# A change to a kernel

A Trainium2 kernel in Tile. Each change is traced through the code before it is run; then its result is given, and at the end why.

## The inputs

From the reference program:

~~~python
D_MODEL = 1024
BATCH = 1
SEQ = 256
DEPTH = 2
GRID_W = 64
CTX_LEN = 256
D_FF = 2816
N_MOD = 9
EPS = 1e-6
NEG = -1e30
SSM_WIDTH = 384
SSM_GROUP = 16
SSM_GROUPS = SSM_WIDTH // SSM_GROUP
SSM_STATE = 64
DT_MIN = 1e-3
DT_MAX = 1e-1
HEAD_DIM = 64
GQA_HEADS = 8
GQA_KV_HEADS = 2
GQA_WIDTH = GQA_HEADS * HEAD_DIM
GQA_KV_WIDTH = GQA_KV_HEADS * HEAD_DIM
WINDOW = 128
Q_BLOCK = 128
ROPE_THETA = 10000.0
NA_HEADS = 8
NA_WIDTH = NA_HEADS * HEAD_DIM
NA_ROWS_MAX = 8
NA_COLS = 16
N_BRANCH = 3
IN_SPLITS = (SSM_WIDTH, GQA_WIDTH, GQA_KV_WIDTH, GQA_KV_WIDTH, NA_WIDTH, NA_WIDTH, NA_WIDTH, N_BRANCH * D_MODEL)
N_IN = SSM_WIDTH + GQA_WIDTH + 2 * GQA_KV_WIDTH + 3 * NA_WIDTH + N_BRANCH * D_MODEL
kernel_name = "hybrid_s5_swa_natten_prefix_dit_block"
_drawn_inputs = setup_inputs
def setup_inputs(seed: int = 0) -> dict:
    key = jax.random.key(seed)
    ks = iter(jax.random.split(key, 40))
    f32 = jnp.float32
    def nrm(shape, s):
        return jax.random.normal(next(ks), shape, f32) * s
    D, F, G, P, I = D_MODEL, D_FF, SSM_GROUPS, SSM_STATE, SSM_GROUP
    return {
        'x': nrm((BATCH, SEQ, D), 1.0),
        'c': nrm((BATCH, D), 1.0),
        'ctx': nrm((BATCH, CTX_LEN, D), 1.0),
        'c_ctx': nrm((D,), 1.0),
        'w_ada': nrm((DEPTH, D, N_MOD * D), 0.5 * D ** -0.5),
        'b_ada': nrm((DEPTH, N_MOD * D), 0.02),
        'norm_g': 1.0 + nrm((DEPTH, 3, D), 0.02),
        'ffn1_wg': nrm((DEPTH, D, F), D ** -0.5),
        'ffn1_wu': nrm((DEPTH, D, F), D ** -0.5),
        'ffn1_wd': nrm((DEPTH, F, D), F ** -0.5),
        'ffn2_wg': nrm((DEPTH, D, F), D ** -0.5),
        'ffn2_wu': nrm((DEPTH, D, F), D ** -0.5),
        'ffn2_wd': nrm((DEPTH, F, D), F ** -0.5),
        'w_in': nrm((DEPTH, D, N_IN), D ** -0.5),
        'ssm_a_re': -0.5 + nrm((DEPTH, 2, G, P), 0.01),
        'ssm_a_im': math.pi * jnp.arange(P, dtype=f32) + nrm((DEPTH, 2, G, P), 0.01),
        'ssm_log_dt': jax.random.uniform(next(ks), (DEPTH, 2, G), f32, math.log(DT_MIN), math.log(DT_MAX)),
        'ssm_b_re': nrm((DEPTH, 2, G, P, I), (2 * I) ** -0.5),
        'ssm_b_im': nrm((DEPTH, 2, G, P, I), (2 * I) ** -0.5),
        'ssm_c_re': nrm((DEPTH, 2, G, I, P), P ** -0.5),
        'ssm_c_im': nrm((DEPTH, 2, G, I, P), P ** -0.5),
        'ssm_d': nrm((DEPTH, SSM_WIDTH), 1.0),
        'ssm_w_glu': nrm((DEPTH, SSM_WIDTH, SSM_WIDTH), SSM_WIDTH ** -0.5),
        'gqa_sink': nrm((DEPTH, GQA_HEADS), 0.5),
        'na_rpb': nrm((DEPTH, NA_HEADS, 2 * NA_ROWS_MAX - 1, 2 * NA_COLS - 1), 0.1),
        'w_p_ssm': nrm((DEPTH, SSM_WIDTH, D), SSM_WIDTH ** -0.5),
        'w_p_gqa': nrm((DEPTH, GQA_WIDTH, D), GQA_WIDTH ** -0.5),
        'w_p_na': nrm((DEPTH, NA_WIDTH, D), NA_WIDTH ** -0.5),
        'w_out': nrm((DEPTH, D, D), D ** -0.5),
        'final_g': 1.0 + nrm((D,), 0.02),
    }
def setup_inputs(seed=0):
    import zlib
    import numpy as np
    out = dict(_drawn_inputs(seed))
    spreads = {}
    factors = {'b_ada': 2.851,
     'norm_g': 8.0,
     'ssm_a_re': 64.0,
     'ssm_a_im': 35.792,
     'ssm_log_dt': 38.616,
     'ssm_b_re': 48.28,
     'ssm_b_im': 46.72,
     'ssm_c_re': 48.032,
     'ssm_c_im': 48.248,
     'gqa_sink': 8.0,
     'na_rpb': 8.0,
     'final_g': 8.576}
    for name, (base, spread) in spreads.items():
        noise = np.random.default_rng([zlib.crc32(name.encode()), seed]).standard_normal(out[name].shape)
        drawn = base * np.exp(spread * noise) if base else spread * noise
        out[name] = __import__('jax').numpy.asarray(drawn.astype(out[name].dtype))
    for name, factor in factors.items():
        out[name] = (out[name] * factor).astype(out[name].dtype)
    return out
~~~

## The kernel

This version passes the check below. Parts that the changes do not touch are left out, as marked.

~~~python
import math
from contextlib import ExitStack
import numpy as np
import concourse.bass as bass
import concourse.tile as tile
from concourse import mybir
from concourse.masks import make_identity
F32 = mybir.dt.float32
F32R = mybir.dt.float32r
I32 = mybir.dt.int32
AF = mybir.ActivationFunctionType
ALU = mybir.AluOpType
AX = mybir.AxisListType
PSUM = bass.MemoryType.PSUM
D, T, L, HALF = 1024, 512, 2, 256
KC = 8
NF = 22
NEG = -1e30
G, SG, NG, SP = 24, 16, 8, 64
CH_U, CH_GK, CH_GV, CH_GQ, CH_NK, CH_NV, CH_NQ, CH_GATE = 0, 3, 4, 5, 9, 13, 17, 21
NCHUNK = 45
def body(tc, A):
    nc = tc.nc
    V, S, PE = nc.vector, nc.scalar, nc.tensor
    es = ExitStack()
    per = es.enter_context(tc.tile_pool(name="per", bufs=1))
    wp = es.enter_context(tc.tile_pool(name="wp", bufs=3))
    npool = es.enter_context(tc.tile_pool(name="np", bufs=2))
    pm = es.enter_context(tc.tile_pool(name="pm", bufs=3, space=PSUM))
    X = per.tile([128, KC, T], F32, name="X")
    Hh = per.tile([128, KC, T], F32R, name="Hh")
    Hl = per.tile([128, KC, T], F32R, name="Hl")
    ident = per.tile([128, 128], F32, name="ident")
    ones = per.tile([128, 1], F32, name="ones")
    zeros = per.tile([1, 1], F32, name="zeros")
    ng = per.tile([128, L, 3, KC], F32, name="ng")
    fg = per.tile([128, KC], F32, name="fg")
    mod = per.tile([128, L, 72, 2], F32, name="mod")
    bada = per.tile([128, L, 72], F32, name="bada")
    coef = per.tile([128, L, 3, 2, KC, 2], F32, name="coef")
    rope = per.tile([128, 2, HALF], F32, name="rope")
    mask = per.tile([128, 2, 128], F32, name="mask")
    sink = per.tile([128, L * 8], F32, name="sink")
    nsink = per.tile([128, L * 8], F32, name="nsink")
    lam = {n: per.tile([128, L * 2 * G], F32, name="lam_" + n) for n in ("re", "im", "cr", "ci", "ec", "es", "r", "r8")}
    sgn = per.tile([128, 2], F32, name="sgn")
    sd = per.tile([128, L, 3], F32, name="sd")
    sel = per.tile([128, SG], F32, name="sel")
    warm = per.tile([1, 1], F32, name="warm")
# ... lines 50 to 53 left out
    def bank(name):
        return pm.tile([128, T], F32, name=name, tag="mm")
    nbank = [bank]
    def norms_in(pool, tag):
        nbank[0] = (lambda name: pool.tile([128, T], F32, name=name, tag=tag)) if pool else bank
    def wload(src, n, pool=None, tag=""):
        raw = wp.tile([128, 1024], F32, name="raw", tag="raw")
        nc.sync.dma_start(raw[:, :n], src)
        hi = (pool or wp).tile([128, 1024], F32R, name="whi", tag="whi" + tag)
        S.activation(hi[:, :n], raw[:, :n], AF.Copy)
        lo = (pool or wp).tile([128, 1024], F32R, name="wlo", tag="wlo" + tag)
        anchor[0] = V.tensor_sub(lo[:, :n], raw[:, :n], hi[:, :n].bitcast(F32)).ins
        return hi, lo
    def mm3(out, wh, wl, ah, al, first, last):
        PE.matmul(out, wh, ah, start=first, stop=False)
        PE.matmul(out, wh, al, start=False, stop=False)
        pe_anchor[0] = PE.matmul(out, wl, ah, start=False, stop=last).ins
    def split(hi, lo, x, scale=1.0):
        S.activation(hi, x, AF.Copy, scale=scale)
        if scale == 1.0:
            r = V.tensor_sub(lo, x, hi.bitcast(F32))
        else:
            r = V.scalar_tensor_tensor(lo, x, scale, hi.bitcast(F32), op0=ALU.mult, op1=ALU.subtract)
        return r.ins
    def stream(s):
        return slice(HALF * s, HALF * s + HALF)
    sums = [None, None]
    def norm_sum(s):
        cs = stream(s)
        acc = npool.tile([128, HALF], F32, name="nacc", tag="nacc")
        for k in range(KC):
            if k == 0:
                S.activation(acc, X[:, 0, cs], AF.Square)
            else:
                sq = npool.tile([128, HALF], F32, name="nsq", tag="nsq")
                sums[0] = S.activation(sq, X[:, k, cs], AF.Square).ins
                sums[1] = V.tensor_add(acc, acc, sq).ins
        return acc
    def norm_total(acc):
        ps, n = nbank[0]("nps"), acc.shape[1] // 128
        for j in range(n):
            PE.matmul(ps[:, j:j + 1], acc[:, 128 * j:128 * j + 128], ones, start=True, stop=True)
        return ps[:, :n]
    def norm_rsqrt(ps):
        n = ps.shape[1]
        nt = npool.tile([128, 4, 4], F32, name="nt", tag="nt")
# ... lines 100 to 102 left out
        V.tensor_scalar(yi, x.bitcast(I32), 1, None, op0=ALU.arith_shift_right)
# ... lines 104 to 107 left out
        V.scalar_tensor_tensor(y, q, 5.0, y, op0=ALU.add, op1=ALU.mult)
# ... lines 109 to 113 left out
    def norm_spread(y):
        R = nbank[0]("nR")
        for j in range(y.shape[1]):
            PE.matmul(R[:, 128 * j:128 * j + 128], y[:, j:j + 1].to_broadcast([128, 128]), ident, start=True, stop=True)
        return R
    def norm(l, i, s, per=KC):
        with tc.issue_after(pe_anchor[0]):
            y = norm_rsqrt(norm_total(norm_sum(s)))
        yield
        with tc.issue_after(pe_anchor[0]):
            R = norm_spread(y)
        for k in range(KC):
            norm_apply(l, i, s, k, R[:, :HALF])
            if k % per == per - 1:
                yield
    def norm_apply(l, i, s, k, R):
        cs = stream(s)
        h = npool.tile([128, HALF], F32, name="nh", tag="nh", bufs=3)
        ca, cb = coef[:, l, i, 0, k, s:s + 1], mod[:, l, 24 * i + k, s:s + 1]
        V.scalar_tensor_tensor(h, X[:, k, cs], ca, R, op0=ALU.mult, op1=ALU.mult)
        S.activation(Hh[:, k, cs], h, AF.Identity, bias=cb)
        anchor[0] = V.scalar_tensor_tensor(Hl[:, k, cs], h, cb, Hh[:, k, cs].bitcast(F32), op0=ALU.add, op1=ALU.subtract).ins
    def evac_x(m, ps, l, i, c0, c1):
        for s in range(c0 // HALF, c1 // HALF):
            a, b = HALF * s, HALF * s + HALF
            V.scalar_tensor_tensor(X[:, m, a:b], ps[:, a - c0:b - c0], coef[:, l, i, 1, m, s:s + 1], X[:, m, a:b],
                                   op0=ALU.mult, op1=ALU.add)
    sdr = tc.dram_tile([2, D], F32, name="sdr")
    def load_rows(sb):
        for s in range(2):
            nc.sync.dma_start(sb[:, s], sdr[s].partition_broadcast(128))
    def ada_chunk(raw, sb, junk, l, j):
        nc.sync.dma_start(raw, A["ada"][l, j])
        for s in range(2):
            V.scalar_tensor_tensor(junk, raw, 1.0, sb[:, s], op0=ALU.mult, op1=ALU.mult,
                                   accum_out=mod[:, l, j, s:s + 1])
    def ada_work(ap, jp, sb, js):
        for l, j in js:
            raw = ap.tile([128, D], F32, name="araw", tag="araw", bufs=3)
            junk = jp.tile([128, D], F32, name="ajunk", tag="ajunk", bufs=1)
            ada_chunk(raw, sb, junk, l, j)
            if j % 8 == 7:
                ada_bias(l, j // 8)
            yield 2.4
    def ada_bias(l, m, k0=0, k1=8, src=None):
        n = k1 - k0
        sl = mod[:, l, 8 * m + k0:8 * m + k1]
        V.tensor_add(sl, sl if src is None else src, bada[:, l, 8 * m + k0:8 * m + k1].unsqueeze(2).to_broadcast([128, n, 2]))
        i = m // 3
        if m % 3 == 1:
            V.scalar_tensor_tensor(coef[:, l, i, 0, k0:k1], sl, 1.0, ng[:, l, i, k0:k1].unsqueeze(2).to_broadcast([128, n, 2]),
                                   op0=ALU.add, op1=ALU.mult)
        if m % 3 == 2:
            V.tensor_scalar(coef[:, l, i, 1, k0:k1], sl, 0.5, None, op0=ALU.mult)
    class Filler:
        def __init__(self, gens, rate):
            self.gens, self.rate, self.credit = [[g, 0] for g in gens], rate, 0.0
        def advance(self, e):
            with tc.issue_after(anchor[0]), tc.issue_after(pe_anchor[0]):
                cost = next(e[0], None)
            if cost is None:
                self.gens.remove(e)
                return 0.0
            e[1] = max(0, -cost)
            return max(0.0, cost)
        def __call__(self, us):
            self.credit = min(self.credit + us * self.rate, 3.0)
            for e in self.gens:
                e[1] -= 1
            while self.credit > 0:
                e = next((e for e in self.gens if e[1] <= 0), None)
                if e is None:
                    return
                self.credit -= self.advance(e)
        def finish(self, *gens):
            for e in list(self.gens):
                while e in self.gens and (not gens or e[0] in gens):
                    self.advance(e)
    def mid_tile(tp, j):
        return tp.tile([128, T], F32R, name="mid", tag=("mh", "ml")[j], bufs=11)
    def mid_tiles(tp):
        return mid_tile(tp, 0), mid_tile(tp, 1)
    def gate_up(tp, mid, pg, pu, a, b):
        N = b - a
        g = tp.tile([128, T], F32, name="gact", tag="gact", bufs=2)
        S.activation(g[:, :N], pg[:, :N], AF.Silu)
        V.tensor_mul(g[:, :N], g[:, :N], pu[:, :N])
        split(mid[0][:, a:b], mid[1][:, a:b], g[:, :N])
    def mm_k(ps, w, k, a, b):
        c = slice(128 * k, 128 * k + 128)
        mm3(ps, w[0][:, c], w[1][:, c], Hh[:, k, a:b], Hl[:, k, a:b], k == 0, k == KC - 1)
    def by_stream(srcs, lat_norm, hook=lambda us: None):
        units = []
        for src in srcs:
# ... lines 208 to 213 left out
        for ps, w in units:
# ... lines 215 to 218 left out
    def ffn_start(tp):
        mids = {}
        with tc.tile_pool(name="st", bufs=1) as st, tc.tile_pool(name="stp", bufs=1, space=PSUM) as stp:
            cT = st.tile([128, KC, 2], F32, name="cT")
            nc.scalar.dma_start(cT, A["cT"])
            pick = st.tile([128, 2], F32, name="pick")
            nc.scalar.dma_start(pick, A["pick"])
            sT = st.tile([128, KC, 32], F32, name="sT")
# ... lines 227 to 237 left out
            for k in range(KC):
                if k < 2:
                    for j in range(2):
                        w = wload(A["up"][0, 0, k, j], 1024, st, f"{k}{j}")
                        units.append((stp.tile([128, T], F32, name="pgu", tag=f"pgu{k}{j}"), w))
# ... lines 243 to 249 left out
                rows = st.tile([128, 2, 128], F32, name="rows", tag="rows", bufs=2)
                S.copy(rows, pr[:, :256].rearrange("p (m c) -> p m c", m=2))
                R = R or norm_spread(norm_rsqrt(norm_total(acc)))
                pt = stp.tile([128, 2, 2], F32, name="pmod", tag="pmod")
# ... lines 254 to 266 left out
            for s in range(2):
                row = wp.tile([128, D], F32, name="row", tag="raw")
# ... lines 269 to 272 left out
    def ffn(tp, l, n, streams, hook, mids=None, before=None, then=None):
        i = 2 * n
        both = len(streams) == 2
        c0 = HALF * streams[0]
        early = []
        def unit(f, j):
            w, ps = early.pop() if early else wload(A["up"][l, n, f, j], 1024), bank("pgu")
            for k in range(KC):
                mm_k(ps[:, :T - c0], w, k, c0, T)
            hook(0.01 * (T - c0))
            return ps
        def up(f, *done):
            mids[f] = mid_tiles(tp)
            pg, pu = [*done, *(unit(f, j) for j in range(len(done), 2))]
            gate_up(tp, mids[f], pg, pu, c0, T)
        def down(half, a, b, between=None):
            N = b - a
# ... lines 290 to 334 left out
    def discretize(tp):
        n = L * 2 * G
        room = [tp.tile([128, 10, n], F32, name=f"dz{i}", tag="big", bufs=4) for i in range(3)]
        cnt = [0]
        def t(dt=F32):
            cnt[0] += 1
            v = room[(cnt[0] - 1) // 10][:, (cnt[0] - 1) % 10]
            return v if dt == F32 else v.bitcast(dt)
        are, aim, ldt = t(), t(), t()
# ... lines 344 to 350 left out
        MAGIC = 12582912.0
        def horner(out, x, cs):
            V.tensor_scalar(out, x, cs[0], cs[1], op0=ALU.mult, op1=ALU.add)
            for c in cs[2:]:
                V.tensor_mul(out, out, x)
                V.tensor_scalar(out, out, c, None, op0=ALU.add)
        def exp(out, x):
            xc, k, r, p, ki = t(), t(), t(), t(), t(I32)
            V.tensor_scalar(xc, x, -87.0, 88.0, op0=ALU.max, op1=ALU.min)
            V.tensor_scalar(k, xc, 1.4426950408889634, MAGIC, op0=ALU.mult, op1=ALU.add)
            V.tensor_scalar(k, k, MAGIC, None, op0=ALU.subtract)
            V.scalar_tensor_tensor(r, k, -0.693359375, xc, op0=ALU.mult, op1=ALU.add)
            V.scalar_tensor_tensor(r, k, 2.12194440e-4, r, op0=ALU.mult, op1=ALU.add)
            horner(p, r, [1.0 / math.factorial(j) for j in range(8, -1, -1)])
            V.tensor_scalar(k, k, 127.0, None, op0=ALU.add)
            V.tensor_copy(ki, k)
            V.tensor_scalar(ki, ki, 23, None, op0=ALU.logical_shift_left)
            V.tensor_mul(out, p, ki.bitcast(F32))
# ... lines 369 to 432 left out
    def tables(l, sp, pa):
        n2 = 2 * G
        lsl = slice(l * n2, l * n2 + n2)
        def small(name, shape):
            return sp.tile(shape, F32, name=name, tag=name)
        def big(name, shape=(128, NG, SG, 8)):
            return sp.tile(list(shape), F32, name=name, tag="big", bufs=4)
        def cmul(o_r, o_i, ar, ai, br, bi, t1, t2):
            V.tensor_mul(t1, ar, br)
            V.tensor_mul(t2, ai, bi)
            V.tensor_sub(o_r, t1, t2)
            V.tensor_mul(t1, ar, bi)
            V.tensor_mul(t2, ai, br)
            V.tensor_add(o_i, t1, t2)
        def table(name, ch, d, falling, k0, w1, w2, pad=False):
            o, t1 = big(name), big(name + "t")
            sh, hs = [128, NG, SG, 8], [128, NG // 2, SG, 8]
# ... lines 450 to 483 left out
        for ch in range(3):
# ... lines 485 to 488 left out
            def cf(n):
                v = lam[n][:, lsl].rearrange("p (d g) -> p d g", d=2)[:, :, 8 * ch:8 * ch + 8]
                return v.unsqueeze(3).to_broadcast([128, 2, NG, SG])
            V.tensor_mul(b1, raw[:, 0], cf("cr"))
            V.tensor_mul(tb, raw[:, 1], cf("ci"))
# ... lines 494 to 505 left out
            kp = pa.tile([128, SG, 16], F32, name="kp", tag="kp", bufs=1)
            for d in range(2):
                LB = table("LB", ch, d, d == 0, 1 - d, b1[:, d], b2[:, d])
                yield 3.5
                yield -1
                if d == 0:
                    PE.matmul(kp, zeros.to_broadcast([1, 128]), zeros.to_broadcast([1, 256]), start=True, stop=False)
                    PE.matmul(kp[:, :, 7], dg, sel, start=False, stop=False)
                for g in (0, 2, 4, 6, 1, 3, 5, 7):
                    q = 32 * (g // 2)
                    PE.matmul(kp[q:q + 32, :, 7 * d:7 * d + 8], y1[:, d, g], LB[:, g], start=False, stop=False)
                if d == 1:
                    PE.matmul(kp, zeros.to_broadcast([1, 128]), zeros.to_broadcast([1, 256]), start=False, stop=True)
                WB = big("WB", (128, NG, 128))
                for q in range(2):
                    pw = pa.tile([128, 4, 128], F32, name="pw", tag="po")
                    for g in range(4):
                        PE.transpose(pw[:, g], LB[:, 4 * q + g], ident)
                    S.copy(WB[:, 4 * q:4 * q + 4], pw)
                nc.sync.dma_start(tabs[l][ch, d, :, :1024], WB)
                yield 0.0
            ks = small("ks", [128, SG, 16])
            V.memset(ks[:, :, 15:16], 0.0)
            S.copy(ks[:, :, :15], kp[:, :, :15])
            yield -1
            kw = big("kw", (128, 8, 128))
# ... lines 532 to 535 left out
            M = big("M")
            for q in range(2):
                pw = pa.tile([128, 4, 128], F32, name="pM", tag="po")
                for t in range(4):
                    PE.transpose(pw[:, t], kw[:, 7 - (4 * q + t)], ident)
                S.copy(M[:, :, :, 4 * q:4 * q + 4].rearrange("p g o t -> p t (g o)"), pw)
            nc.sync.dma_start(mtab[l][ch], M)
            yield 0.0
            for d in range(2):
                WC = table("WC", ch, d, d == 1, 1 - d, y1[:, d], y2[:, d], pad=True)
                nc.sync.dma_start(tabs[l][ch, d, :, 1024:2048], WC)
                yield 3.6
            Ec, Es = big("Ec", (128, 2, NG, 64)), big("Es", (128, 2, NG, 64))
# ... lines 549 to 551 left out
            for j in range(6):
# ... lines 553 to 555 left out
                if j == 0:
                    V.tensor_copy(Ec[:, :, :, 1:2], er)
                    V.tensor_copy(Es[:, :, :, 1:2], ei)
                else:
                    cmul(Ec[:, :, :, m:2 * m], Es[:, :, :, m:2 * m], Ec[:, :, :, :m], Es[:, :, :, :m], er, ei,
                         t1[:, :, :, :m], t2[:, :, :, :m])
                yield 0.5 + 0.1 * m
            for d in range(2):
                nc.sync.dma_start(tabs[l][ch, d, :, 2048:2560], Ec[:, d])
                nc.sync.dma_start(tabs[l][ch, d, :, 2560:], Es[:, d])
            yield 0.0
    def mixer(l):
        last = l == 1
        c0 = HALF if last else 0
        N = T - c0
        x0 = c0 // 8
        streams = (1,) if last else (0, 1)
        xs, mi = ExitStack(), ExitStack()
        mo = xs.enter_context(tc.tile_pool(name=f"mo{l}", bufs=1))
        gq = mo.tile([128, 4, T], F32, name="gq")
        nq = mo.tile([128, 4, T], F32, name="nq")
        yP = mo.tile([128, 3, 8, 64], F32, name="yP")
        sp = mi.enter_context(tc.tile_pool(name=f"sp{l}", bufs=1))
        ip = mi.enter_context(tc.tile_pool(name=f"at{l}", bufs=1))
        pa = mi.enter_context(tc.tile_pool(name=f"pa{l}", bufs=2, space=PSUM))
        gk = ip.tile([128, T], F32, name="gk")
        nk = ip.tile([128, 4, T], F32, name="nk")
        vt = ip.tile([128, 4, 640], F32, name="vt")
        uP = [sp.tile([128, 8, 64], F32, name="uP", tag=t, bufs=1) for t in ("t1", "t2", "z")]
        def proj(j, a, b):
            wh, wl = wload(A["win"][l, j], 1024)
            ps = bank("pp")
            for k in range(KC):
                w = slice(128 * k, 128 * k + 128)
                mm3(ps[:, :b - a], wh[:, w], wl[:, w], Hh[:, k, a:b], Hl[:, k, a:b], k == 0, k == KC - 1)
            return ps
        def rotate(ps, out, scale):
            sw = sp.tile([128, HALF], F32, name="rsw", tag="rsw")
            for b in range(4):
                S.activation(sw[32 * b:32 * b + 32], ps[32 * (b ^ 1):32 * (b ^ 1) + 32], AF.Copy, scale=scale)
            V.scalar_tensor_tensor(out, ps, scale, rope[:, 0], op0=ALU.mult, op1=ALU.mult)
            V.tensor_mul(sw, sw, rope[:, 1])
            V.tensor_add(out, out, sw)
        def v_proj(j, col):
            ps = proj(j, 0, T)
            vf = ip.tile([128, T], F32, name="vf", tag="pr", bufs=2)
            S.copy(vf, ps)
            pt = pa.tile([128, 4, 128], F32, name="pvt", tag="pt", bufs=1)
            for b in range(4):
                PE.transpose(pt[:, b], vf[:, 128 * b:128 * b + 128], ident)
            S.copy(vt[:, :, col:col + 128], pt)
        def gqa_proj(then):
            ps = proj(CH_GK, 0, T)
            S.copy(gk[:, :HALF], ps[:, :HALF])
            rotate(ps[:, HALF:], gk[:, HALF:], 1.0)
            v_proj(CH_GV, 0)
            then()
            for c in range(4):
                ps = proj(CH_GQ + c, c0, T)
                if not last:
                    S.activation(gq[:, c, :HALF], ps[:, :HALF], AF.Copy, scale=0.125)
                rotate(ps[:, HALF - c0:N], gq[:, c, HALF:], 0.125)
                then()
        def na_proj(then):
            for c in range(4):
                ps = proj(CH_NK + c, 0, T)
                S.copy(nk[:, c], ps)
                then()
            for c in range(4):
                v_proj(CH_NV + c, 128 + 128 * c)
                then()
            for c in range(4):
                ps = proj(CH_NQ + c, c0, T)
                S.activation(nq[:, c, c0:], ps[:, :N], AF.Copy, scale=0.125)
        def softmax(ps, nk_, ptb, c, h, tag, bufs):
            n = 128 * nk_
            st = ip.tile([128, 4], F32, name="st", tag="st", bufs=6)
            V.tensor_reduce(st[:, 0:1], ps[:, :n], axis=AX.X, op=ALU.max, negate=True)
            if h is not None:
                V.tensor_scalar(st[:, 0:1], st[:, 0:1], nsink[:, l * 8 + h:l * 8 + h + 1], None, op0=ALU.min)
            p = ip.tile([128, T], F32, name="pr", tag="pr", bufs=2)
            S.activation(p[:, :n], ps[:, :n], AF.Exp, bias=st[:, 0:1], accum_out=st[:, 1:2])
            if h is not None:
                S.activation(st[:, 2:3], sink[:, l * 8 + h:l * 8 + h + 1], AF.Exp, bias=st[:, 0:1])
                V.tensor_add(st[:, 1:2], st[:, 1:2], st[:, 2:3])
            V.reciprocal(st[:, 3:4], st[:, 1:2])
            V.tensor_scalar(p[:, :n], p[:, :n], st[:, 3:4], None, op0=ALU.mult)
            pt = pa.tile([128, 4, 128], F32, name="pt", tag=tag, bufs=bufs)
            for b in range(nk_):
                PE.transpose(pt[:, b], p[:, 128 * b:128 * b + 128], ident)
            S.copy(ptb[:, :nk_, c], pt[:, :nk_])
        halves = (slice(0, 64), slice(64, 128))
        def values(nk_, ptb, cols, out):
            po = pa.tile([128, T], F32, name="po", tag="po")
            for j in range(nk_):
                for hf, r in enumerate(halves):
                    PE.matmul(po[r, :HALF], vt[:, j, cols[hf]], ptb[hf][:, j], start=j == 0, stop=j == nk_ - 1)
            S.copy(out, po[:, :HALF] if len(out.shape) == 2 else po[:, :HALF].rearrange("p (c q) -> p c q", c=2))
        def gqa():
            for s in streams:
                nk_ = 4 if s else 2
                for b in range(2):
                    q0 = HALF * s + 128 * b
                    for c in range(4):
                        if c % 2 == 0:
                            ptb = [ip.tile([128, 4, 2, 128], F32, name="ptb", tag="ptb", bufs=4) for hf in range(2)]
                        ps = [pa.tile([128, T], F32, name="sc", tag="sc", bufs=2) for hf in range(2)]
                        for hf, r in enumerate(halves):
                            PE.matmul(ps[hf][:, :128 * nk_], gq[r, c, q0:q0 + 128], gk[r, :128 * nk_], start=True, stop=True)
                        for hf in range(2):
                            if s:
                                k0 = HALF + 128 * (1 - b)
                                V.tensor_add(ps[hf][:, k0:k0 + 128], ps[hf][:, k0:k0 + 128], mask[:, b])
                            softmax(ps[hf], nk_, ptb[hf], c % 2, 4 * hf + c, "pt", 1)
                        if c % 2:
                            values(nk_, ptb, halves, gq[:, c - 1:c + 1, q0:q0 + 128])
        def na():
            for s in streams:
                nk_ = 4 if s else 2
                for c in range(4):
                    if s:
                        bias = sp.tile([128, 2, 2, HALF], F32, name="bias", tag=("M", "WB", "E", "M")[c])
                        nc.sync.dma_start(bias, A["rpb"][l, c])
                    ptb = [(ip.tile([128, 4, 2, 128], F32, name="ptb", tag="ptb", bufs=4)) for hf in range(2)]
                    for b in range(2):
                        q0 = HALF * s + 128 * b
                        ps = [pa.tile([128, T], F32, name="sc", tag="sc", bufs=2) for hf in range(2)]
                        for hf, r in enumerate(halves):
                            PE.matmul(ps[hf][:, :128 * nk_], nq[r, c, q0:q0 + 128], nk[r, c, :128 * nk_], start=True, stop=True)
                        for hf in range(2):
                            if s:
                                V.tensor_add(ps[hf][:, HALF:], ps[hf][:, HALF:], bias[:, hf, b])
                            softmax(ps[hf], nk_, ptb[hf], b, None, "pt", 1)
                    v0 = 128 + 128 * c
                    values(nk_, ptb, (slice(v0, v0 + 64), slice(v0 + 64, v0 + 128)), nq[:, c, HALF * s:HALF * s + HALF])
        def ssm():
            ud = tc.dram_tile([G, SG, 8, 64], F32, name=f"ud{l}")
            yd = tc.dram_tile([G, SG, 8, 64], F32, name=f"yd{l}")
            def med(name, bufs=1):
                return sp.tile([128, NG, 64], F32, name=name, tag=name, bufs=bufs)
            rv = lambda x: x.rearrange("p g (h c) -> p (g h) c", h=2)
            fl = lambda x: x.rearrange("p g c -> p (g c)")
            Us, WCs, zps, Ms = {}, {}, {}, {}
            def states(ch, d):
                if d == 0:
                    Ms[ch] = sp.tile([128, NG, 128], F32, name="M", tag="M")
                    nc.sync.dma_start(Ms[ch], mtab[l][ch])
                WB = sp.tile([128, NG, 128], F32, name="WB", tag="WB")
                nc.sync.dma_start(WB, tabs[l][ch, d, :, :1024])
                E = sp.tile([128, 2, NG, 64], F32, name="E", tag="E")
                nc.sync.dma_start(E, tabs[l][ch, d, :, 2048:])
                WCs[ch, d] = sp.tile([128, NG, 128], F32, name="WC", tag="WC", bufs=2)
                nc.sync.dma_start(WCs[ch, d], tabs[l][ch, d, :, 1024:2048])
                g0 = l * 2 * G + d * G + 8 * ch
                Dk = med("Dk")
                V.tensor_copy(Dk, lam["r8"][:, g0:g0 + 8].unsqueeze(2).to_broadcast([128, NG, 64]))
                V.memset(Dk[:, :, 0:1], 0.0)
                pw = pa.tile([128, NG, 64], F32, name="pW", tag="po")
                for g in range(NG):
                    PE.matmul(pw[:, g], WB[:, g], Us[ch][:, g], start=True, stop=True)
                sw = med("sw")
                S.copy(sw[0:64], pw[64:128])
                S.copy(sw[64:128], pw[0:64])
                t1, t2 = med("t1"), med("t2")
                if d == 0:
                    V.tensor_mul(t1, pw, E[:, 0])
                    V.tensor_mul(t2, sw, E[:, 1])
                else:
                    V.tensor_mul(rv(t1), rv(pw)[:, :, ::-1], rv(E[:, 0]))
                    V.tensor_mul(rv(t2), rv(sw)[:, :, ::-1], rv(E[:, 1]))
# ... lines 726 to 728 left out
                zs = med("sw")
                S.copy(zs[0:64], z[64:128])
                S.copy(zs[64:128], z[0:64])
                t1, t2 = med("t1"), med("t2")
                V.tensor_mul(t1, z, E[:, 0])
                V.tensor_mul(t2, zs, E[:, 1])
                zp = zps[ch, d] = med("zp", 2)
                if d == 0:
                    V.memset(zp[:, :, 0:1], 0.0)
                    V.tensor_add(zp[:, :, 1:], t1[:, :, :63], t2[:, :, :63])
                else:
                    V.memset(zp[:, :, 31:32], 0.0)
                    V.tensor_add(zp[:, :, 30::-1], t1[:, :, :31], t2[:, :, :31])
                    V.tensor_add(zp[:, :, 63:31:-1], t1[:, :, 31:63], t2[:, :, 31:63])
            def readout(ch):
                py = pa.tile([128, NG, 64], F32, name="py", tag="po")
                for g in range(NG):
                    PE.matmul(py[:, g, x0:], Ms[ch][:, g], Us[ch][:, g, x0:], start=True, stop=False)
                    for d in range(2):
                        PE.matmul(py[:, g, x0:], WCs[ch, d][:, g], zps[ch, d][:, g, x0:], start=False, stop=d == 1)
                Y = med("Dk")
                S.copy(Y[:, :, x0:], py[:, :, x0:])
                ydc = yd[8 * ch:8 * ch + 8]
                nc.sync.dma_start(ydc.rearrange("g o t c -> (o t) g c")[:, :, x0:], Y[:, :, x0:])
                nc.sync.dma_start(yP[:, ch, :, x0:], ydc.rearrange("g o t c -> (g o) t c")[:, :, x0:])
            def load_u(ch):
                Us[ch] = med("U", 2)
                nc.sync.dma_start(Us[ch], ud[8 * ch:8 * ch + 8].rearrange("g i t c -> (i t) g c"))
            for ch in range(3):
                nc.sync.dma_start(ud[8 * ch:8 * ch + 8].rearrange("g i t x -> (g i) (t x)"), uP[ch].rearrange("p t x -> p (t x)"))
                if ch < 2:
                    load_u(ch)
# ... lines 761 to 772 left out
            yield
        norms_in(pa, "sc")
        for c, ps in enumerate(by_stream([A["win"][l, CH_U + c] for c in range(3)], norm(l, 1, 1))):
            S.copy(uP[c], ps.rearrange("p (c t) -> p t c", t=8))
        norms_in(None, None)
        steps = ssm()
        next(steps)
        def pump(n=1):
            with tc.issue_after(pe_anchor[0]):
                for _ in range(n):
                    next(steps, None)
        gqa_proj(pump)
        gqa()
        na_proj(pump)
        pump(9)
        na()
        def gate(j):
            ps = proj(CH_GATE + j, c0, T)
            th = mo.tile([128, T], F32, name="th", tag="th", bufs=3)
            last_gate[0] = S.activation(th[:, :N], ps[:, :N], AF.Tanh, scale=0.5).ins
            return th
        last_gate = [None]
        ths = [gate(j) for j in range(3)]
        mi.close()
        gp = xs.enter_context(tc.tile_pool(name=f"mg{l}", bufs=1))
        p3 = xs.enter_context(tc.tile_pool(name=f"p3{l}", bufs=3, space=PSUM))
        yh = gp.tile([128, 11, T], F32R, name="yh")
        yl = gp.tile([128, 11, T], F32R, name="yl")
        nat = lambda x: x.rearrange("p (x t) -> p x t", t=8)
        ty = [yP[:, c, :, x0:].rearrange("p t x -> p x t") for c in range(3)]
        S.activation(yP[:, :, :, x0:].rearrange("p c t x -> p (c t) x"), yP[:, :, :, x0:].rearrange("p c t x -> p (c t) x"),
                     AF.Gelu_apprx_tanh)
        for c in range(3):
            split(nat(yh[:, c, c0:]), nat(yl[:, c, c0:]), ty[c])
        pgs = []
        for c in range(3):
            wh, wl = wload(A["wglu"][l, c], 384)
            ps = bank("pgl")
            for k in range(3):
                w = slice(128 * k, 128 * k + 128)
                mm3(ps[:, :N], wh[:, w], wl[:, w], yh[:, k, c0:], yl[:, k, c0:], k == 0, k == 2)
            pgs.append(ps)
        for c in range(3):
            g = pgs[c][:, :N]
            S.activation(g, g, AF.Tanh, scale=0.5)
            V.scalar_tensor_tensor(ty[c], nat(g), 1.0, ty[c], op0=ALU.add, op1=ALU.mult)
            glu_last = split(nat(yh[:, c, c0:]), nat(yl[:, c, c0:]), ty[c], scale=0.5)
        for src, o in ((gq, 3), (nq, 7)):
            for c in range(4):
                split(yh[:, o + c, c0:], yl[:, o + c, c0:], src[:, c, c0:])
        mh = gp.tile([128, KC, T], F32R, name="mgh")
        ml = gp.tile([128, KC, T], F32R, name="mgl")
        spans = ((0, 3), (3, 7), (7, 11))
        later = Filler([], 0.34)
        if l == 0:
            sb = mo.tile([128, 2, D], F32, name="sb", tag="gq")
            load_rows(sb)
            rw = mo.tile([128, 2, D], F32, name="rw", tag="nq")
            def ada_late():
                for j in range(40, 64):
                    junk = p3.tile([128, D], F32, name="ajunk", tag="ajunk", bufs=1)
                    ada_chunk(rw[:, j % 2], sb, junk, 0, j)
                    if j % 8 == 7:
                        ada_bias(0, j // 8)
                    yield 2.4
            anchor[0] = glu_last
            later.gens.append([ada_late(), 0])
        for m in range(KC):
            acc = gp.tile([128, T], F32, name="macc", tag="macc")
            for b, (k0, k1) in enumerate(spans):
                th = gate(3 * m + b) if m else ths[b]
                wh, wl = wload(A["wp"][l, m][:, 128 * k0:128 * k1], 128 * (k1 - k0))
                pp = p3.tile([128, T], F32, name="pbr", tag="pbr")
                for k in range(k0, k1):
                    w = slice(128 * (k - k0), 128 * (k - k0) + 128)
                    mm3(pp[:, :N], wh[:, w], wl[:, w], yh[:, k, c0:], yl[:, k, c0:], k == k0, k == k1 - 1)
                if b == 0:
                    V.scalar_tensor_tensor(acc[:, :N], th[:, :N], 1.0, pp[:, :N], op0=ALU.add, op1=ALU.mult)
                else:
                    V.scalar_tensor_tensor(th[:, :N], th[:, :N], 1.0, pp[:, :N], op0=ALU.add, op1=ALU.mult)
                    V.tensor_add(acc[:, :N], acc[:, :N], th[:, :N])
                if m:
                    later(0.01 * N + 0.00125 * N * (k1 - k0))
            split(mh[:, m, c0:], ml[:, m, c0:], acc[:, :N])
        later.finish()
        with tc.issue_after(last_gate[0]):
            S.activation(warm, zeros, AF.Silu)
        norms_in(p3, "pbr")
        for s in streams:
            a, b = HALF * s, HALF * s + HALF
            ctx_norm = norm(l, 2, 0, 2) if s and not last else iter(())
            for m in range(KC):
                if m >= 2:
# ... lines 866 to 868 left out
                for k in range(KC):
                    w = slice(128 * k, 128 * k + 128)
                    mm3(ps[:, :HALF], wh[:, w], wl[:, w], mh[:, k, a:b], ml[:, k, a:b], k == 0, k == KC - 1)
                evac_x(m, ps, l, 1, a, b)
# ... lines 873 to 876 left out
    for l in range(L):
        with ExitStack() as fs:
            ap = fs.enter_context(tc.tile_pool(name=f"ada{l}", bufs=1))
            tp = fs.enter_context(tc.tile_pool(name=f"fa{l}", bufs=1))
            sb = ap.tile([128, 2, D], F32, name="sb")
# ... lines 882 to 889 left out
            ts_ = fs.enter_context(tc.tile_pool(name=f"ts{l}", bufs=1))
            pt_ = fs.enter_context(tc.tile_pool(name=f"pt{l}", bufs=2, space=PSUM))
            jp = fs.enter_context(tc.tile_pool(name=f"jp{l}", bufs=1, space=PSUM))
            def s5_work():
                if l == 0:
                    yield from discretize(ts_)
                yield from tables(l, ts_, pt_)
# ... lines 897 to 899 left out
            def ctx_norm():
                hook.finish(ada)
                yield from norm(l, 1, 0, 2)
# ... lines 903 to 907 left out
        with tc.tile_pool(name=f"fb{l}", bufs=1) as tp:
            if l == 0:
                with tc.tile_pool(name="ada9", bufs=1) as ap, tc.tile_pool(name="jp9", bufs=1, space=PSUM) as jp:
                    norms_in(jp, "norm")
                    sb = ap.tile([128, 2, D], F32, name="sb")
# ... lines 913 to 915 left out
                    def ctx_norm():
                        hook.finish()
                        yield from norm(1, 0, 0, 2)
                    ffn(tp, 0, 1, (0, 1), hook, None, lambda: hook.finish(gate), ctx_norm())
                norms_in(None, None)
            else:
                ffn(tp, l, 1, (1,), lambda us: None)
    with tc.tile_pool(name="fin", bufs=1) as tp:
        R = norm_spread(norm_rsqrt(norm_total(norm_sum(1))))[:, :HALF]
        for k in range(KC):
            o = tp.tile([128, HALF], F32, name="o", tag="o", bufs=4)
            V.scalar_tensor_tensor(o, X[:, k, HALF:], fg[:, k:k + 1], R, op0=ALU.mult, op1=ALU.mult)
            nc.sync.dma_start(A["out"][:, k], o)
    es.close()
def prep(inp):
# ... lines 931 to 936 left out
    for n in range(2):
        for l in range(L):
            for j, s in enumerate(("wg", "wu")):
                up[l, n, :, j] = inp[f"ffn{n + 1}_{s}"][l].reshape(KC, 128, NF, 128).transpose(2, 1, 0, 3)
            dn[l, n] = inp[f"ffn{n + 1}_wd"][l].reshape(2, 11, 128, KC, 128).transpose(0, 3, 2, 1, 4)
# ... lines 942 to 946 left out
    o["pick"] = f(np.tile(np.eye(32, 2, dtype=np.float32), (4, 1)))
# ... lines 948 to 958 left out
    gate = np.concatenate([og + b * D + m * 128 + np.arange(128) for m in range(KC) for b in range(3)])
    cols = np.concatenate([ou + np.arange(384), ogk + kd, ogv + np.arange(128), ogq + hd, onk + np.arange(512),
                           onv + np.arange(512), onq + np.arange(512), gate])
    o["win"] = f(inp["w_in"][:, :, cols].reshape(L, KC, 128, NCHUNK, 128).transpose(0, 3, 2, 1, 4)).reshape(L, NCHUNK, 128, 1024)
    wpc = np.concatenate([inp["w_p_ssm"], inp["w_p_gqa"][:, hv], inp["w_p_na"]], 1)
    o["wp"] = f(wpc.reshape(L, 11, 128, KC, 128).transpose(0, 3, 2, 1, 4)).reshape(L, KC, 128, 1408)
# ... lines 965 to 972 left out
    c4 = np.tile(co, (4, 1))
    s4 = np.concatenate([-si, si, -si, si])
    o["rope"] = f(np.stack([c4, s4], 1))
    o["sel"] = f(np.tile(np.eye(SG, dtype=np.float32), (8, 1)))
    i, j = np.arange(128)[:, None], np.arange(128)[None]
    o["mask"] = f(np.stack([np.where(j <= i, 0.0, NEG), np.where(j >= i, 0.0, NEG)], 1).astype(np.float32))
    o["sink"] = f(np.broadcast_to(inp["gqa_sink"].reshape(1, L * 8), (128, L * 8)))
    q, k = np.arange(HALF)[:, None], np.arange(HALF)[None]
    qc, kc, qr, kr = q % 64, k % 64, q // 64, k // 64
    st = np.clip(qc - 8, 0, 48)
    ok = (kc >= st) & (kc < st + 16)
    rpb = inp["na_rpb"][:, :, kr - qr + 7, np.clip(kc - qc + 15, 0, 30)]
    rpb = np.where(ok, rpb, np.float32(NEG))
    o["rpb"] = f(rpb.reshape(L, 4, 2, 2, 128, HALF).transpose(0, 1, 4, 2, 3, 5))
    def dup(a):
        v = a.transpose(3, 0, 1, 2).reshape(SP, L * 2 * G)
        return f(np.concatenate([v, v]))
    o["s_are"] = dup(inp["ssm_a_re"])
    o["s_aim"] = dup(inp["ssm_a_im"])
# ... lines 992 to 996 left out
    o["sd"] = f(inp["ssm_d"].reshape(L, 3, 128).transpose(2, 0, 1))
    return o
def kernel(**inputs):
    import concourse.bacc as bacc
    from concourse.bass_utils import run_bass_kernel_spmd
    nc = bacc.Bacc("TRN2", target_bir_lowering=False, num_devices=1)
    arrays = prep({k: np.asarray(v) for k, v in inputs.items()})
    aps = {n: nc.dram_tensor(n, a.shape, mybir.dt.from_np(a.dtype), kind="ExternalInput").ap() for n, a in arrays.items()}
    aps["out"] = nc.dram_tensor("out_0_dram", (128, KC, HALF), F32, kind="ExternalOutput").ap()
    with tile.TileContext(nc) as tc:
        body(tc, aps)
    r = run_bass_kernel_spmd(nc, [arrays], core_ids=[0])
    y = r.results[0]["out_0_dram"]
    return np.ascontiguousarray(y.transpose(2, 1, 0).reshape(1, HALF, D))
~~~

## The check

Each version is built for the chip and then run in the instruction-level simulator with its race detector on. The run must end, and the outputs must be finite and agree with the reference within bounds. A version can fail by a data race, a semaphore race, a deadlock, NaN or inf, wrong values, a read of memory that it has not written, or a refusal by the build. The simulator fills memory that was never written with NaN and refuses most reads of bytes that still belong to an earlier tile. Tile gives a tile its slot at its first write; tiles of one tag take their slots in the order in which the code first writes them, while other ready work may be reordered; a deadlock over slots is found when the kernel is built.

## Change 1, to the kernel above

~~~diff
--- before.py
+++ after.py
@@ -578,9 +578,6 @@
         sp = mi.enter_context(tc.tile_pool(name=f"sp{l}", bufs=1))
         ip = mi.enter_context(tc.tile_pool(name=f"at{l}", bufs=1))
         pa = mi.enter_context(tc.tile_pool(name=f"pa{l}", bufs=2, space=PSUM))
-        gk = ip.tile([128, T], F32, name="gk")
-        nk = ip.tile([128, 4, T], F32, name="nk")
-        vt = ip.tile([128, 4, 640], F32, name="vt")
         uP = [sp.tile([128, 8, 64], F32, name="uP", tag=t, bufs=1) for t in ("t1", "t2", "z")]
         def proj(j, a, b):
             wh, wl = wload(A["win"][l, j], 1024)
@@ -589,44 +586,43 @@
                 w = slice(128 * k, 128 * k + 128)
                 mm3(ps[:, :b - a], wh[:, w], wl[:, w], Hh[:, k, a:b], Hl[:, k, a:b], k == 0, k == KC - 1)
             return ps
-        def rotate(ps, out, scale):
+        halves = (slice(0, 64), slice(64, 128))
+        def rotate(ps, scale):
+            out = sp.tile([128, HALF], F32, name="rot", tag="rot")
             sw = sp.tile([128, HALF], F32, name="rsw", tag="rsw")
             for b in range(4):
                 S.activation(sw[32 * b:32 * b + 32], ps[32 * (b ^ 1):32 * (b ^ 1) + 32], AF.Copy, scale=scale)
             V.scalar_tensor_tensor(out, ps, scale, rope[:, 0], op0=ALU.mult, op1=ALU.mult)
             V.tensor_mul(sw, sw, rope[:, 1])
             V.tensor_add(out, out, sw)
-        def v_proj(j, col):
+            return out
+        def put_q(Q, cs, x, scale=1.0):
+            for hf, r in enumerate(halves):
+                hi = Q[r, hf, cs]
+                S.activation(hi, x[r], AF.Copy, scale=scale)
+                V.scalar_tensor_tensor(Q[halves[1 - hf], hf, cs], x[r], scale, hi.bitcast(F32), op0=ALU.mult, op1=ALU.subtract)
+        def put_k(K, cs, x):
+            for hf, r in enumerate(halves):
+                hi = K[r, hf, 0, cs]
+                S.activation(hi, x[r], AF.Copy)
+                S.activation(K[halves[1 - hf], hf, 0, cs], x[r], AF.Copy)
+                V.tensor_sub(K[r, hf, 1, cs], x[r], hi.bitcast(F32))
+                V.tensor_sub(K[halves[1 - hf], hf, 1, cs], x[r], hi.bitcast(F32))
+        def stack_q():
+            return ip.tile([128, 2, T], F32R, name="Q", tag="Q", bufs=2)
+        def stack_k():
+            return ip.tile([128, 2, 2, T], F32R, name="K", tag="K", bufs=2)
+        lat, ctx = slice(HALF, T), slice(0, HALF)
+        def v_proj(j):
             ps = proj(j, 0, T)
             vf = ip.tile([128, T], F32, name="vf", tag="pr", bufs=2)
             S.copy(vf, ps)
             pt = pa.tile([128, 4, 128], F32, name="pvt", tag="pt", bufs=1)
             for b in range(4):
                 PE.transpose(pt[:, b], vf[:, 128 * b:128 * b + 128], ident)
-            S.copy(vt[:, :, col:col + 128], pt)
-        def gqa_proj(then):
-            ps = proj(CH_GK, 0, T)
-            S.copy(gk[:, :HALF], ps[:, :HALF])
-            rotate(ps[:, HALF:], gk[:, HALF:], 1.0)
-            v_proj(CH_GV, 0)
-            then()
-            for c in range(4):
-                ps = proj(CH_GQ + c, c0, T)
-                if not last:
-                    S.activation(gq[:, c, :HALF], ps[:, :HALF], AF.Copy, scale=0.125)
-                rotate(ps[:, HALF - c0:N], gq[:, c, HALF:], 0.125)
-                then()
-        def na_proj(then):
-            for c in range(4):
-                ps = proj(CH_NK + c, 0, T)
-                S.copy(nk[:, c], ps)
-                then()
-            for c in range(4):
-                v_proj(CH_NV + c, 128 + 128 * c)
-                then()
-            for c in range(4):
-                ps = proj(CH_NQ + c, c0, T)
-                S.activation(nq[:, c, c0:], ps[:, :N], AF.Copy, scale=0.125)
+            vt = ip.tile([128, 4, 128], F32, name="vt", tag="vt", bufs=2)
+            S.copy(vt, pt)
+            return vt
         def softmax(ps, nk_, ptb, c, h, tag, bufs):
             n = 128 * nk_
             st = ip.tile([128, 4], F32, name="st", tag="st", bufs=6)
@@ -644,50 +640,61 @@
             for b in range(nk_):
                 PE.transpose(pt[:, b], p[:, 128 * b:128 * b + 128], ident)
             S.copy(ptb[:, :nk_, c], pt[:, :nk_])
-        halves = (slice(0, 64), slice(64, 128))
-        def values(nk_, ptb, cols, out):
+        def values(nk_, ptb, vt, out):
             po = pa.tile([128, T], F32, name="po", tag="po")
             for j in range(nk_):
                 for hf, r in enumerate(halves):
-                    PE.matmul(po[r, :HALF], vt[:, j, cols[hf]], ptb[hf][:, j], start=j == 0, stop=j == nk_ - 1)
-            S.copy(out, po[:, :HALF] if len(out.shape) == 2 else po[:, :HALF].rearrange("p (c q) -> p c q", c=2))
-        def gqa():
+                    PE.matmul(po[r, :HALF], vt[:, j, r], ptb[hf][:, j], start=j == 0, stop=j == nk_ - 1)
+            S.copy(out, po[:, :HALF])
+        def attend(K, Q, vt, out, heads, bias):
             for s in streams:
                 nk_ = 4 if s else 2
+                extra = bias() if s else None
+                ptb = [ip.tile([128, 4, 2, 128], F32, name="ptb", tag="ptb", bufs=4) for hf in range(2)]
                 for b in range(2):
                     q0 = HALF * s + 128 * b
-                    for c in range(4):
-                        if c % 2 == 0:
-                            ptb = [ip.tile([128, 4, 2, 128], F32, name="ptb", tag="ptb", bufs=4) for hf in range(2)]
-                        ps = [pa.tile([128, T], F32, name="sc", tag="sc", bufs=2) for hf in range(2)]
-                        for hf, r in enumerate(halves):
-                            PE.matmul(ps[hf][:, :128 * nk_], gq[r, c, q0:q0 + 128], gk[r, :128 * nk_], start=True, stop=True)
-                        for hf in range(2):
-                            if s:
-                                k0 = HALF + 128 * (1 - b)
-                                V.tensor_add(ps[hf][:, k0:k0 + 128], ps[hf][:, k0:k0 + 128], mask[:, b])
-                            softmax(ps[hf], nk_, ptb[hf], c % 2, 4 * hf + c, "pt", 1)
-                        if c % 2:
-                            values(nk_, ptb, halves, gq[:, c - 1:c + 1, q0:q0 + 128])
-        def na():
-            for s in streams:
-                nk_ = 4 if s else 2
-                for c in range(4):
-                    if s:
-                        bias = sp.tile([128, 2, 2, HALF], F32, name="bias", tag=("M", "WB", "E", "M")[c])
-                        nc.sync.dma_start(bias, A["rpb"][l, c])
-                    ptb = [(ip.tile([128, 4, 2, 128], F32, name="ptb", tag="ptb", bufs=4)) for hf in range(2)]
-                    for b in range(2):
-                        q0 = HALF * s + 128 * b
-                        ps = [pa.tile([128, T], F32, name="sc", tag="sc", bufs=2) for hf in range(2)]
-                        for hf, r in enumerate(halves):
-                            PE.matmul(ps[hf][:, :128 * nk_], nq[r, c, q0:q0 + 128], nk[r, c, :128 * nk_], start=True, stop=True)
-                        for hf in range(2):
-                            if s:
-                                V.tensor_add(ps[hf][:, HALF:], ps[hf][:, HALF:], bias[:, hf, b])
-                            softmax(ps[hf], nk_, ptb[hf], b, None, "pt", 1)
-                    v0 = 128 + 128 * c
-                    values(nk_, ptb, (slice(v0, v0 + 64), slice(v0 + 64, v0 + 128)), nq[:, c, HALF * s:HALF * s + HALF])
+                    ps = [pa.tile([128, T], F32, name="sc", tag="sc", bufs=2) for hf in range(2)]
+                    for hf in range(2):
+                        for j in range(2):
+                            PE.matmul(ps[hf][:, :128 * nk_], Q[:, hf, q0:q0 + 128], K[:, hf, j, :128 * nk_], start=j == 0, stop=j == 1)
+                    for hf in range(2):
+                        if s:
+                            k0, n, x = extra(hf, b)
+                            V.tensor_add(ps[hf][:, k0:k0 + n], ps[hf][:, k0:k0 + n], x)
+                        softmax(ps[hf], nk_, ptb[hf], b, heads[hf], "pt", 1)
+                values(nk_, ptb, vt, out[:, HALF * s:HALF * s + HALF])
+        def gqa(then):
+            ps = proj(CH_GK, 0, T)
+            K = stack_k()
+            put_k(K, ctx, ps[:, :HALF])
+            put_k(K, lat, rotate(ps[:, HALF:], 1.0))
+            vt = v_proj(CH_GV)
+            then()
+            window = lambda: lambda hf, b: (HALF + 128 * (1 - b), 128, mask[:, b])
+            for c in range(4):
+                ps = proj(CH_GQ + c, c0, T)
+                Q = stack_q()
+                if not last:
+                    put_q(Q, ctx, ps[:, :HALF], 0.125)
+                put_q(Q, lat, rotate(ps[:, HALF - c0:N], 0.125))
+                then()
+                attend(K, Q, vt, gq[:, c], (c, 4 + c), window)
+        def na(then):
+            for c in range(4):
+                ps = proj(CH_NK + c, 0, T)
+                K = stack_k()
+                put_k(K, slice(0, T), ps)
+                then()
+                vt = v_proj(CH_NV + c)
+                then()
+                ps = proj(CH_NQ + c, c0, T)
+                Q = stack_q()
+                put_q(Q, slice(c0, T), ps[:, :N], 0.125)
+                def bias():
+                    t = ip.tile([128, 2, 2, HALF], F32, name="bias", tag="bias")
+                    nc.sync.dma_start(t, A["rpb"][l, c])
+                    return lambda hf, b: (HALF, HALF, t[:, hf, b])
+                attend(K, Q, vt, nq[:, c], (None, None), bias)
         def ssm():
             ud = tc.dram_tile([G, SG, 8, 64], F32, name=f"ud{l}")
             yd = tc.dram_tile([G, SG, 8, 64], F32, name=f"yd{l}")
@@ -781,11 +788,9 @@
             with tc.issue_after(pe_anchor[0]):
                 for _ in range(n):
                     next(steps, None)
-        gqa_proj(pump)
-        gqa()
-        na_proj(pump)
+        gqa(pump)
+        na(pump)
         pump(9)
-        na()
         def gate(j):
             ps = proj(CH_GATE + j, c0, T)
             th = mo.tile([128, T], F32, name="th", tag="th", bufs=3)
@@ -999,7 +1004,7 @@
 def kernel(**inputs):
     import concourse.bacc as bacc
     from concourse.bass_utils import run_bass_kernel_spmd
-    nc = bacc.Bacc("TRN2", target_bir_lowering=False, num_devices=1)
+    nc = bacc.Bacc("TRN2", target_bir_lowering=False, num_devices=1, dynamic_dma_scratch_size=1024)
     arrays = prep({k: np.asarray(v) for k, v in inputs.items()})
     aps = {n: nc.dram_tensor(n, a.shape, mybir.dt.from_np(a.dtype), kind="ExternalInput").ap() for n, a in arrays.items()}
     aps["out"] = nc.dram_tensor("out_0_dram", (128, KC, HALF), F32, kind="ExternalOutput").ap()
~~~

### Trace

1. Hunks in order.
- Hunk 1 removes `gk`, `nk` and `vt` from pool `ip`.
- Hunk 2 makes `rotate` return a tile of tag `rot` in `sp`. It adds `put_q`, `put_k`, `stack_q` (tag `Q`, two slots, F32R) and `stack_k` (tag `K`, two slots, F32R). `v_proj` now returns a `vt` tile of two slots, and both projection functions go.
- Hunk 3 merges the two attention loops into `attend`, with `gqa(then)` and `na(then)` around it. The bias moves from `sp` tags `M`, `WB`, `E` to `ip` tag `bias`.
- Hunk 4 changes the call order: `na` now runs before `pump(9)`.
- Hunk 5 passes `dynamic_dma_scratch_size=1024`.

2. Space, in bytes per partition.
- Removed: `gk` 512*4 = 2048, `nk` 4*512*4 = 8192, `vt` 4*640*4 = 10240, together 20480.
- Added: `Q` 2*512*4*2 slots = 8192, `K` 2*2*512*4*2 slots = 16384, `vt` 4*128*4*2 = 4096, `bias` 2*2*256*4 = 4096, `rot` 256*4 = 1024, together 33792.
- Growth is 13312. Tags `M`, `WB` and `E` keep 4096 each from `states`, so losing the bias frees nothing there.
- The Trainium skill puts the SWDGE descriptor ring carveout at 16 KiB per partition. If the argument is in bytes per partition, 16384 - 1024 = 15360 comes back, more than 13312, with 2048 to spare over the old layout. The full total cannot be formed, because `ssm`, `states` and others are partly left out.

3. Does anything need the smaller ring? Every printed DMA is `nc.sync.dma_start` or `nc.scalar.dma_start`. The Trainium skill's DMA page says that those are HWDGE and that HWDGE has no SBUF descriptor ring. No printed line issues from GpSimd, so the reduction takes nothing from printed code.

4. What does `put_q` write? For hf=0, r = 0:64: `hi = Q[0:64, 0, cs]` receives the rounded scaled x[0:64], and `Q[64:128, 0, cs]` receives x[0:64]*scale - hi. For hf=1, `Q[64:128, 1]` is hi of x[64:128] and `Q[0:64, 1]` is lo. Each (partition half, hf) is written once and no second write hits a hi region. All 128 rows of both planes are filled over `cs`.

5. What does `put_k` write? For hf=0: plane 0 rows 0:64 hi, rows 64:128 the same hi from `S.activation(K[halves[1 - hf], hf, 0, cs], x[r], AF.Copy)`. Plane 1 has lo in rows 0:64 and again in rows 64:128. For hf=1 the source is x[64:128], mirrored. The four writes per hf are disjoint; `hi` is read by the two subtractions after ACT wrote it, a dependency that Tile tracks.

6. Arithmetic. In the score for hf=0, j=0 gives hi_q·hi_k + lo_q·hi_k over 128 rows, and j=1 gives hi_q·lo_k + lo_q·lo_k. The sum is (hi_q+lo_q)·(hi_k+lo_k), the whole product. For hf=1 hi sits in rows 64:128 of Q, but K holds equal values in both halves, so pairing still holds. The scale 0.125 is applied once, in `rotate` or in `put_q`: for rotated q the call `put_q(Q, lat, rotate(..., 0.125))` leaves scale at 1.0, and the ctx part gets 0.125 from put_q on raw ps. There is no doubling.

7. Are the operands legal? Outputs cross from partitions 0:64 to 64:128 on VectorE, while the old crossings, such as `S.copy(sw[0:64], pw[64:128])`, are on ScalarE. The Trainium skill's rule for VectorE concerns two SBUF inputs starting in different quadrants; it treats the output's quadrant separately. Here `x[r]` and `hi` both start at r, whether x is PSUM (`ps`) or SBUF (`rot`). At most one tensor input is PSUM. Matmul operands are both F32R, as in `mm3`, and the moving width is 512 or 256, one bank. Outputs into F32R are written as F32R by ACT and VectorE, as `split` does. This closes.

8. Reads before writes, layer 0, GQA. `K` ctx 0:256 and lat 256:512 are both put; `Q` likewise since `not last`. Stream 0 reads Q at q0 = 0,128 and K to 256; stream 1 reads q0 = 256,384 and K to 512. Layer 1: c0 = 256, N = 256, `ps[:, HALF - c0:N]` = ps[:, 0:256], which goes to Q[.., 256:512]. Only stream 1 runs, at q0 256 and 384. Q columns 0:256 stay unwritten and unread. For NA, `slice(c0, T)` with `ps[:, :N]` has matching widths of 512 or 256, and K covers 0:512.

9. Output coverage. `values` writes `out[:, HALF*s:HALF*s+HALF]` for `gq[:, c]` and `nq[:, c]`, all four c. The later read is `src[:, c, c0:]`, exactly the written columns. No line still reads a query from gq or nq.

10. Head order. Old GQA used `4 * hf + c` with gk half hf and vt columns `halves[hf]`. Now `heads=(c, 4 + c)`, K plane hf from half hf, and `vt[:, j, r]`. For NA, vt of chunk c was columns 128+128c onward; now it is a tile of its own. The probability tile index was c%2 over heads in GQA; it is now b over query blocks, and `ptb[hf][:, j]` is [128,2,128] into 256 columns in q order, as NA had. This matches.

11. Bias and mask. `window()` returns a function giving (HALF + 128*(1-b), 128, mask[:, b]), the old k0. `bias()` gives (256, 256, t[:, hf, b]), the old slice. For s=0 `extra` is None and is guarded by `if s`. The lambda is called in the same c iteration, so c and t are right.

12. Slots and possible deadlock. Question: can a tag need a slot whose release comes later in code order?
- `K`: GQA holds one over four c; NA c=0 takes the second; c=1 takes the first, whose last reader (GQA c=3) is earlier in code. `Q` and `vt` alternate in the same way.
- `bias`, one slot: c=1's DMA needs c=0's adds, already written earlier.
- `rot` and `rsw`, one slot each: the readers in put_q or put_k precede the next rotate.
- `mm` in PSUM: each projection's ps is consumed before the next one's use matters.
- `ptb`, four slots: two per stream. `sc`, two slots: both are released within a b iteration. `pt`, one slot: a transpose, then a copy.
No circle appears.

13. Pump interleaving. Old count 5 + 8 + 9 = 22; new: GQA one plus four, NA two times four, then 9, again 22. Printed `states` and `readout` contain no yield, so `po` tiles close inside a call; which calls fall in a step is left out. `issue_after(pe_anchor[0])` ties a step's PE work to the latest `mm3`, traced earlier, so the edge points backward. With the bias out of `M`, `WB`, `E`, NA before `pump(9)` takes no slot that SSM holds.

14. Names. `halves` is now defined before its users, and `values` and `v_proj` are called with their new signatures. `ctx`/`lat` are slices local to mixer. PSUM accumulation: each `ps[hf]` is its own bank, with j=0 start and j=1 stop consecutive, so no other group opens in it.

15. Weighing. No fault was found. The riskiest new access is the VectorE write into the opposite partition half, closed by both inputs starting at r in `put_q` and `put_k`. Next is space, closed by 15360 against 13312 on the stated reading of the scratch argument. The forecast is that the check passes.

Verdict before the run: it passes the check (chance of passing: 84 in 100).

### Result

The version passed the check. It also gave the right result on a Trainium2 chip.

## Why change 1 passed

A near version deadlocked:

~~~text
DeadlockException: Deadlock detected!
Tile sb_6766 (needed by I-6767, InstDMACopy from kernel.py::144) is waiting for a slot of tag 'gq' of pool 'mo0' (bufs=1); all of that tag's slots are held by gq_4031.
Tile bias_5702 (needed by I-5703, InstDMACopy from kernel.py::695) is waiting for a slot of tag 'M' of pool 'sp0' (bufs=1); all of that tag's slots are held by M_5258.
Tile sc_5738 (needed by I-5740, InstMatmult from kernel.py::659) is waiting for a slot of tag 'sc' (without tag= or offset=, a tile's tag is its name) of pool 'pa0' (bufs=2); all of that tag's slots are held by sc_5706, sc_5707.
[cut]
~~~

From that version to this one:

~~~diff
--- before.py
+++ after.py
@@ -692,5 +692,5 @@
                 put_q(Q, slice(c0, T), ps[:, :N], 0.125)
                 def bias():
-                    t = sp.tile([128, 2, 2, HALF], F32, name="bias", tag=("M", "WB", "E", "M")[c])
+                    t = ip.tile([128, 2, 2, HALF], F32, name="bias", tag="bias")
                     nc.sync.dma_start(t, A["rpb"][l, c])
                     return lambda hf, b: (HALF, HALF, t[:, hf, b])
~~~

The riskiest place is the score bias, because `na(pump)` now runs before `pump(9)`, while SSM steps are still pending. In the kernel before the change, `na()` came after `pump(9)`, so borrowing `M`, `WB` and `E` for the bias followed the SSM tiles' last pumped use.

The near version still took `sp.tile(..., tag=("M", "WB", "E", "M")[c])`. Its message says that bias_5702 waits for tag 'M' of pool 'sp0', held by M_5258. `states` writes that tile as `Ms[ch]`, and `readout` reads it with `PE.matmul(py[:, g, x0:], Ms[ch][:, g], ...)`, likely in a later pump. That readout needs a `po` slot, and likely queues there behind the `values` of the very attention that wants the bias. sc_5738 waits on sc_5706 and sc_5707, likely the scores whose `V.tensor_add` needs that bias. The `gq` line, where sb_6766 waits on gq_4031, is likely downstream.

The passing line is `t = ip.tile([128, 2, 2, HALF], F32, name="bias", tag="bias")`. This slot's only readers are NA's own adds, all traced before the next bias. The rule, from Tile's slot order and the message, is that a tile may not wait for a slot whose release depends on work held behind that same tile.

The trace in hindsight. The forecast was right. Step 13 decided it: "With the bias out of `M`, `WB`, `E`, NA before `pump(9)` takes no slot that SSM holds"; step 12 closed the new one-slot `bias` tag. One clause of step 12 is false but harmless: the last reader of `rsw` is `V.tensor_add(out, out, sw)` inside `rotate`, not `put_q` or `put_k`; it still precedes the next `rotate`, so the slot closes. The recount of space gives 33792 added, 20480 removed, growth 13312, against 15360 from the scratch argument if it counts bytes per partition. The pump count is 22 before and after.

Step 2 rested on that reading and on a total that cannot be formed; the result settles that the layout fits, not the unit. Step 13 left open which calls fall in which step, in the left-out lines of `ssm`; the build found no cycle. The cross-half VectorE writes of step 7 ran correctly on the chip.

To carry over. When attention is moved ahead of pending generator steps, check each tag it borrows from those steps: a slot still awaiting a later readout can close a cycle, and a tag of its own, as `bias` has here, removes it.
